# A change to a kernel

A Trainium2 kernel in raw Bass. Each change is traced through the code before it is run; then its result is given, and at the end why.

## The inputs

From the reference program:

~~~python
D_MODEL = 2048
BATCH = 1
SEQ = 256
DEPTH = 1
N_META = 16
D_MIX = D_MODEL
D_SC = D_MIX // 2
D_CF = D_MIX - D_SC
SC_WIDTH = 3
CF_WIDTH = 31
D_IN = 3 * D_SC + 2 * D_CF
D_FF = 5632
FFN_RES_SCALE = 0.5
EPS = 1e-6
kernel_name = "hymba_parallel_shortconv_conformer_macaron"
_drawn_inputs = setup_inputs
def setup_inputs(seed: int = 0) -> dict:
    key = jax.random.key(seed)
    ks = jax.random.split(key, 24)
    f32 = jnp.float32
    nrm = lambda k, shape, scale: (jax.random.normal(k, shape, f32) * scale).astype(f32)
    gain = lambda k, shape: 1.0 + 0.05 * jax.random.normal(k, shape, f32)
    L = DEPTH
    return {
        "x": jax.random.normal(ks[0], (BATCH, SEQ, D_MODEL), f32),
        "meta_tokens": nrm(ks[1], (N_META, D_MODEL), 1.0),
        "ffn1_norm": gain(ks[2], (L, D_MODEL)),
        "ffn1_w_gate": nrm(ks[3], (L, D_MODEL, D_FF), D_MODEL ** -0.5),
        "ffn1_w_up": nrm(ks[4], (L, D_MODEL, D_FF), D_MODEL ** -0.5),
        "ffn1_w_down": nrm(ks[5], (L, D_FF, D_MODEL), D_FF ** -0.5),
        "mix_norm": gain(ks[6], (L, D_MODEL)),
        "w_in": nrm(ks[7], (L, D_MODEL, D_IN), D_MODEL ** -0.5),
        "b_in": nrm(ks[8], (L, D_IN), 0.02),
        "conv_sc_w": nrm(ks[9], (L, SC_WIDTH, D_SC), SC_WIDTH ** -0.5),
        "conv_cf_w": nrm(ks[10], (L, CF_WIDTH, D_CF), CF_WIDTH ** -0.5),
        "conv_cf_b": nrm(ks[11], (L, D_CF), 0.02),
        "ln_cf_g": gain(ks[12], (L, D_CF)),
        "ln_cf_b": nrm(ks[13], (L, D_CF), 0.02),
        "w_out": nrm(ks[14], (L, D_MIX, D_MODEL), D_MIX ** -0.5),
        "ffn2_norm": gain(ks[15], (L, D_MODEL)),
        "ffn2_w_gate": nrm(ks[16], (L, D_MODEL, D_FF), D_MODEL ** -0.5),
        "ffn2_w_up": nrm(ks[17], (L, D_MODEL, D_FF), D_MODEL ** -0.5),
        "ffn2_w_down": nrm(ks[18], (L, D_FF, D_MODEL), D_FF ** -0.5),
        "final_norm": gain(ks[19], (D_MODEL,)),
    }
def setup_inputs(seed=0):
    import zlib
    import numpy as np
    out = dict(_drawn_inputs(seed))
    spreads = {}
    factors = {'b_in': 2.828, 'conv_cf_b': 4.561, 'ln_cf_g': 2.959, 'ln_cf_b': 8.0, 'ffn2_norm': 3.503}
    for name, (base, spread) in spreads.items():
        noise = np.random.default_rng([zlib.crc32(name.encode()), seed]).standard_normal(out[name].shape)
        drawn = base * np.exp(spread * noise) if base else spread * noise
        out[name] = __import__('jax').numpy.asarray(drawn.astype(out[name].dtype))
    for name, factor in factors.items():
        out[name] = (out[name] * factor).astype(out[name].dtype)
    return out
~~~

## The kernel

This version passes the check below. Parts that the changes do not touch are left out, as marked.

~~~python
from contextlib import ExitStack
import concourse.bass as bass
from concourse import mybir
ALU = mybir.AluOpType
ACT = mybir.ActivationFunctionType
F32 = mybir.dt.float32
F32R = mybir.dt.float32r
P = 128
EPS = 1e-6
BLOCK = 1024
RING = 4
BANK = 512
SET = 4
def build(nc, x, meta_tokens, ffn1_norm, ffn1_w_gate, ffn1_w_up, ffn1_w_down, mix_norm, w_in, b_in,
          conv_sc_w, conv_cf_w, conv_cf_b, ln_cf_g, ln_cf_b, w_out,
          ffn2_norm, ffn2_w_gate, ffn2_w_up, ffn2_w_down, final_norm, out):
    D = x.shape[2]
    SEQ = x.shape[1]
    META = meta_tokens.shape[0]
    T = META + SEQ
    FF = ffn1_w_gate.shape[2]
    KD = D // P
    KF = FF // P
    DS = conv_sc_w.shape[2]
    KS = DS // P
    SCW = conv_sc_w.shape[1]
    CFW = conv_cf_w.shape[1]
    PAD = CFW - 1 - META
    HALVES = SEQ // P
# ... lines 30 to 36 left out
    N_DOWN = KF // 2
    N_B = KD // 2
# ... lines 39 to 42 left out
    block0, group0, n_groups, n_blocks = {}, {}, {}, {}
# ... lines 44 to 49 left out
    before = {b[0]: a[0] for a, b in zip(sizes, sizes[1:])}
    with ExitStack() as ctx:
        def sb(name, shape, dt=F32):
            return ctx.enter_context(nc.sbuf_tensor(name, shape, dt))
# ... lines 54 to 70 stand in the diff
        sq_sum = step[:, 0, :]
        rstd = sb("rstd", [P, T])
        tok = sb("tok", [P, 4, HALVES])
        tok_sums = sb("tok_sums", [P, HALVES, G_D])
        t12 = sb("t12", [P, 4, T])
        t1, t2 = t12[:, 0:2, :], t12[:, 2:4, :]
        res = sb("res", [P, KD, T])
        par = sb("par", [P, 4, P])
        ident = sb("ident", [P, P])
        ones = sb("ones", [P, P])
        ones_r = sb("ones_r", [P, P], F32R)
        x_sums, meta_sum = tok[:, 0:3, :].rearrange("p s h -> p h s"), tok[:, 3, 0:1]
        def at(name, offset, shape, dt=F32):
# ... lines 84 to 144 stand in the diff
        cs = at("cs", mix_at + 5 * KS * tile_bytes, [P, KS, SEQ])
        zc = at("zc", mix_at + 6 * KS * tile_bytes, [P, KS, SEQ])
        z = at("z", mix_at + 7 * KS * tile_bytes, [P, KS, PAD + T])
        ln_at = mix_at + 7 * KS * tile_bytes + 4 * KS * (PAD + T)
# ... lines 149 to 159 left out
        for name, _, n in rows0:
            row0[name] = used
            used += n
        row0["sc_w"] = used
        n_rows = [used + SCW * KS, b_in.shape[1] // P, P, CFW * KS - P]
        def param(name, i):
# ... lines 166 to 171 stand in the diff
            row = k * KS + c
            return par[:, 2 + row // P, row % P:row % P + 1]
        raw_loaded = [sem(f"raw_loaded{i}") for i in range(RING)]
        hi_ready = sem("hi_ready")
        lo_ready = sem("lo_ready")
        block_used = sem("block_used")
        emptied = sem("emptied")
# ... lines 179 to 181 left out
        first_hi, first_lo, x_squared = sem("first_hi"), sem("first_lo"), sem("x_squared")
# ... lines 183 to 187 left out
        gain_of = {"start": "ffn1", "down1": "mix", "out_cf": "ffn2"}
        xhi_ready, xlo_ready, sq_ready, sum_ready, stats_done, var_ready, sd_ready, newton = (
            {n: sem(f"{what}_{n}") for n in gain_of}
            for what in ("xhi_ready", "xlo_ready", "sq_ready", "sum_ready", "stats_done", "var_ready",
                         "sd_ready", "newton"))
        silu_ready, prod_ready, ahi_ready, alo_ready = (
            {n: sem(f"{what}_{n}") for n in ("gu1", "gu2")}
            for what in ("silu_ready", "prod_ready", "ahi_ready", "alo_ready"))
# ... lines 196 to 205 left out
        ysc_ready, ysc_hi, ysc_lo = sem("ysc_ready"), sem("ysc_hi"), sem("ysc_lo")
        ln_mean_done, ln_mu_set, centred = sem("ln_mean_done"), sem("ln_mu_set"), sem("centred")
        ln_sq, ln_var_sum, ln_var_done = sem("ln_sq"), sem("ln_var_sum"), sem("ln_var_done")
        ln_folded, gain_halved = sem("ln_folded"), sem("gain_halved")
        ln_var, ln_sd, ln_newton, normed = sem("ln_var"), sem("ln_sd"), sem("ln_newton"), sem("normed")
        ycf_ready, ycf_hi, ycf_lo = sem("ycf_ready"), sem("ycf_hi"), sem("ycf_lo")
# ... lines 212 to 217 stand in the diff
        def slot(phase, g, i):
            return (n_blocks[phase] * g + i) % RING if isinstance(g, int) else i % RING
        def turn(phase, g, i):
            if isinstance(g, int):
# ... lines 222 to 250 left out
            if n > 1:
                body(n - 1, 1)
        width = {"gu1": T, "down1": T, "ag": T, "cv": NEAR, "b": SEQ, "out_sc": SEQ, "out_cf": SEQ,
# ... lines 254 to 259 stand in the diff
                  "b": [2, 2, 0, 1, 1, 2, 2, 2] * G_B,
                  "out_sc": [0, 0, 0, 3, 4, 2]}
# ... lines 262 to 273 left out
        HALF_BLOCK = slice(0, 2), slice(2, 4)
        block = ctx.enter_context(nc.Block())
        @block.sync
        def _(sp):
# ... lines 278 to 282 left out
            def load_x(i):
                cols = slice(i * (D // 4), (i + 1) * (D // 4))
                sp.dma_start(x_tok[:, :, cols],
                             x[0, :, cols].rearrange("(h p) d -> p h d", p=P)).then_inc(x_loaded[i], 16)
            def load_first(src):
                dst = raw[0][:, :].rearrange("p (c n) -> p c n", c=4)
# ... lines 289 to 293 left out
            def load(phase, g, i, src, n):
                ahead, s = before_block(phase, g, i), slot(phase, g, i)
                if not isinstance(ahead, int) or ahead >= RING:
                    sp.wait_ge(lo_ready, ahead - (RING - 1))
# ... lines 298 to 312 stand in the diff
                            load(phase, g, i, src, 256)
                over_groups(sp, phase, body)
            def single(phase, w, first_row):
                rows = w.rearrange("(k c p) n -> k p c n", c=2, p=P)
# ... lines 317 to 366 left out
        def _(pe):
# ... lines 368 to 395 left out
            pe.transpose(ps[:, 3, 0:KD], gain_rows[:, :], ident[0:KD, 0:KD]).then_inc(gain_turned, 1)
# ... lines 397 to 399 left out
            for h in range(HALVES):
                m = pe.transpose(ps[:, 7, h * P:(h + 1) * P], m_rows[:, h, :], ident[:, :])
# ... lines 402 to 407 stand in the diff
                pe.matmul(dst, w_high, act_low, start=False, stop=False)
                return pe.matmul(dst, w_low, act_high, start=False, stop=last)
            def start_group(phase, g):
                if phase != "gu1" or not isinstance(g, int) or g > 0:
                    pe.wait_ge(emptied, banks_before(phase, g) - SET)
# ... lines 413 to 421 left out
            def paired(phase, norm):
                toks = tokens(phase)
                def body(g, parity):
                    first_group = isinstance(g, int) and g == 0
# ... lines 426 to 430 left out
                    for i in range(n_blocks[phase]):
                        s = slot(phase, g, i)
                        opening = norm == "start" and first_group
                        if opening and i == 0:
                            pe.wait_ge(first_lo, 1)
                        else:
                            start_block(phase, g, i)
# ... lines 438 to 474 stand in the diff
                for i in range(n_blocks[phase]):
                    s = slot(phase, g, i) if isinstance(g, int) else (n_blocks[phase] * parity + i) % RING
                    start_block(phase, g, i)
                    if ready is not None and isinstance(g, int) and g == 0:
                        pe.wait_ge(ready, per_block(i))
                    w_hi, w_lo = block_weights(phase, g, i)
                    for j in range(SET):
                        for c in range(2):
                            k = 2 * i + c
                            cols = slice(j * P, (j + 1) * P)
# ... lines 485 to 490 left out
            def last_group(g):
# ... lines 492 to 495 left out
                def half_block(i, h):
                        s = slot("down2", g, i)
                        toks = slice(h * P, (h + 1) * P)
                        dst = ps[:, HALVES * g + h, :]
# ... lines 500 to 509 stand in the diff
                    start_block("down2", g, i)
                    if g == 0:
                        pe.wait_ge(alo_ready["gu2"], i + 1)
# ... lines 513 to 537 left out
            def layernorm_sums(b):
# ... lines 539 to 543 left out
                if b == 10:
                    pe.wait_ge(sum_low, nth_sum["ln_var"])
                    pe.wait_ge(emptied, banks_before("out_sc", 2))
                    sum_over_partitions(ps[:, SET, SEQ:2 * SEQ], slice(0, SEQ)).then_inc(ln_var_done, 1)
                    pe.wait_ge(ln_var_done, 1)
                if b == 7:
                    pe.wait_ge(ln_mu_set, 1)
                if b == 11:
# ... lines 552 to 562 stand in the diff
                             ysc_lo, lambda i: i + 1, layernorm_sums)
            for g in range(G_D):
                single_group("out_cf", g, g % 2, y_hi, y_lo, KS, slice(0, SEQ), KS,
# ... lines 566 to 570 left out
        def _(act):
            act.dma_start(gain_rows[0:KD, :], ffn1_norm[0].rearrange("(r p) -> r p", p=P)).then_inc(gain_loaded, 16)
            def high(phase, g, i):
# ... lines 574 to 576 left out
                if not isinstance(ahead, int) or ahead >= RING:
                    act.wait_ge(block_used, ahead - (RING - 1))
                act.activation(block_weights(phase, g, i)[0], raw_rows(phase, s), ACT.Copy).then_inc(hi_ready, 1)
# ... lines 580 to 588 stand in the diff
                    act.wait_ge(sum_ready[norm], t - 1)
                act.activation(sq[:, t % 2, toks], res[:, t, toks], ACT.Square).then_inc(sq_ready[norm], 1)
# ... lines 591 to 605 left out
            def root(norm, phase):
                act.wait_ge(var_ready[norm], 1)
                act.activation(step[:, 1, tokens(phase)], step[:, 0, tokens(phase)],
                               ACT.Sqrt).then_inc(sd_ready[norm], 1)
            def finish(now, phase, g, at_step):
                read = banks_before(phase, g) if phase else 0
# ... lines 612 to 623 stand in the diff
                        square("ag", phase, SET * g + j)
                if phase == "down2" and at_step == 0:
                    for h in range(HALVES):
                        token_squares(g, h)
                if phase == "out_cf" and at_step == 0:
                    for j in range(SET):
# ... lines 630 to 641 stand in the diff
                if phase == "cv" and at_step == 1:
                    for c in (2 * g, 2 * g + 1):
                        act.wait_ge(cv_ready, c + 1)
                        act.activation(cs[:, c, :], t2[:, c % 2, NEAR - SEQ - SCW + 1:NEAR - SCW + 1], ACT.Copy,
                                       scale=param("sc_w", c)).then_inc(sc_first, 1)
# ... lines 647 to 694 left out
                               accum_out=x_sums[:, h, half:half + 1]).then_inc(x_squared, 1)
            act.wait_ge(gain_turned, 1)
# ... lines 697 to 709 stand in the diff
            high("gu1", 0, 1)
            for q in range(1, 4):
                high("gu1", 0, 2 * q)
# ... lines 713 to 766 left out
            for cols in out_pieces[1:3]:
                act.activation(o_tok[:, 1, cols], o_tok[:, 1, cols], ACT.Copy,
                               scale=tok[:, 3, 1:2]).then_inc(o_scaled_s, 1)
# ... lines 770 to 773 left out
        def _(dve):
            dve.memset(ones[:, :], 1.0).then_inc(ones_set, 1)
            def low(phase, g, i):
                s = slot(phase, g, i)
                dve.wait_ge(hi_ready, before_block(phase, g, i) + 1)
                w_hi, w_lo = block_weights(phase, g, i)
                dve.tensor_tensor(w_lo, raw_rows(phase, s), w_hi.bitcast(F32),
# ... lines 781 to 791 stand in the diff
                dve.wait_ge(sum_high, 1 + nth_sum[n])
                dve.tensor_tensor(sum_lo[:, toks], total, sum_hi[:, toks].bitcast(F32),
                                  ALU.subtract).then_inc(sum_low, 1)
            def add_square(phase, norm, t):
                toks = tokens(phase)
# ... lines 797 to 812 left out
            def newton_step(dst, var, y, q, steps):
# ... lines 814 to 816 left out
                dve.tensor_tensor(q, q, y, ALU.mult).then_inc(steps, 1)
                dve.wait_ge(steps, 3)
                dve.tensor_scalar(q, q, -0.5, 1.5, ALU.mult, ALU.add).then_inc(steps, 1)
                dve.wait_ge(steps, 4)
                dve.tensor_tensor(dst, q, y, ALU.mult).then_inc(steps, 1)
# ... lines 822 to 827 stand in the diff
                bank = SET * ((g if isinstance(g, int) else parity_of[0]) % 2)
                w, toks = width[phase], tokens(phase)
                read = banks_before(phase, g)
                ended = before_block(phase, g, n_blocks[phase])
                if phase in ("gu1", "ag", "cv", "gu2"):
# ... lines 833 to 862 stand in the diff
                        dve.scalar_tensor_tensor(t2[:, j, 0:w], t2[:, j, 0:w], bias_in(2 * KS + c),
                                                 t1[:, j, 0:w], ALU.add, ALU.mult).then_inc(cv_ready, 1)
                if phase == "cv" and at_step == 2:
# ... lines 866 to 874 left out
                if phase == "b" and at_step == 0:
                    dve.wait_ge(block_used, ended)
                    for c in range(SET * g, SET * (g + 1), 2):
# ... lines 878 to 881 left out
                        for t in (c, c + 1):
                            dve.scalar_tensor_tensor(y_f[:, t, :], y_f[:, t, :], bias_in(t), cs[:, t, :],
                                                     ALU.add, ALU.mult).then_inc(ysc_ready, 1)
                    for c in range(SET * g, SET * (g + 1), 2):
                        dve.wait_ge(ysc_hi, c // 2 + 1)
                        dve.tensor_tensor(y_lo[:, c:c + 2, :], y_f[:, c:c + 2, :], y_hi[:, c:c + 2, :].bitcast(F32),
                                          ALU.subtract).then_inc(ysc_lo, 1)
# ... lines 889 to 899 stand in the diff
                            add_square("gu2", phase, SET * g + j)
                    if phase == "down1" and at_step:
# ... lines 902 to 904 left out
                if phase == "down2" and at_step == 0:
                    dve.wait_ge(block_used, ended)
                    for h in range(HALVES):
                        piece = o_tok[:, h, out_pieces[g]]
# ... lines 909 to 994 left out
            def copy_pair(q):
                dve.wait_ge(x_turned, 2 * q + 2)
                dve.tensor_copy(res[:, 2 * q:2 * q + 2, META:T],
                                ps[:, 4 + q % 3, :].rearrange("p (c t) -> p c t", c=2)).then_inc(emptied, 2)
            copy_pair(0)
            dve.wait_ge(meta_turned, 1)
            dve.tensor_copy(res[:, :, 0:META],
# ... lines 1002 to 1014 stand in the diff
            for q in range(1, 4):
                copy_pair(2 * q)
# ... lines 1017 to 1124 left out
~~~

## The check

Each version is built for the chip and then run in the instruction-level simulator with its race detector on. The run must end, and the outputs must be finite and agree with the reference within bounds. A version can fail by a data race, a semaphore race, a deadlock, NaN or inf, wrong values, a read of memory that it has not written, or a refusal by the build. The simulator fills memory that was never written with NaN and refuses most reads of bytes that still belong to an earlier tile.

## Change 1, to the kernel above

~~~diff
--- before.py
+++ after.py
@@ -54,17 +54,17 @@
         def sem(name):
             return ctx.enter_context(nc.semaphore(name))
         ps = ctx.enter_context(nc.psum_tensor("ps", [P, 2 * SET, BANK], F32))
-        ROW_BLOCK, BUFFER = T, 4 * T
-        sb("to_rows", [P, (192 - nc.sbuf_base) % 256 // 32 * 8])
+        BUFFER = 4 * T
+        sb("to_rows", [P, -nc.sbuf_base % 256 // 32 * 8])
         x_at = nc.sbuf_base
         sb("x_region", [P, 2 * KD * T])
         a_at = nc.sbuf_base
         sb("a_region", [P, 2 * KF * T])
-        gain1 = sb("gain1", [P, KD])
         raw = [sb(f"raw{i}", [P, BLOCK]) for i in range(RING)]
         w_at = nc.sbuf_base
         sb("w_region", [P, 2 * RING * BUFFER])
-        assert w_at % 256 == 0 and x_at % 256 == a_at % 256 == 192 and 4 * BUFFER % 256 == 0
+        gain1 = sb("gain1", [P, KD])
+        assert w_at % 256 == x_at % 256 == a_at % 256 == 0 and 4 * BUFFER % 256 == 0
         sq_at = nc.sbuf_base
         sq = sb("sq", [P, 2, T])
         step = sb("step", [P, 2, T])
@@ -84,61 +84,60 @@
             return nc.alloc_sbuf_tensor_at(name, shape, dt, offset=offset)
         sum_hi = at("sum_hi", sq_at, [P, T], F32R)
         sum_lo = at("sum_lo", sq_at + 4 * T, [P, T], F32R)
-        x_hi = at("x_hi", x_at, [P, KD, T], F32R)
-        x_lo = at("x_lo", x_at + 4 * KD * T, [P, KD, T], F32R)
-        x2_hi = at("x2_hi", x_at + 0, [P, KD, SEQ], F32R)
-        x2_lo = at("x2_lo", x_at + 0 + 4 * KD * SEQ, [P, KD, SEQ], F32R)
-        def weights(name, rows, pitch, shift):
+        x_rows = at("x_rows", x_at, [P, KD, 2 * T], F32R)
+        x2_hi = at("x2_hi", x_at + 192, [P, KD, SEQ], F32R)
+        x2_lo = at("x2_lo", x_at + 192 + 4 * KD * SEQ, [P, KD, SEQ], F32R)
+        HIGH_SEQ, HIGH_META = slice(0, SEQ), slice(SEQ, T)
+        LOW_META, LOW_SEQ = slice(T, T + META), slice(T + META, 2 * T)
+        def weights(name, rows, pitch, shift, low_shift=None):
             n = BLOCK // rows
-            lead = shift(0) % 32 // 4
-            both = [[at(f"{name}_{part}{s}", w_at + 4 * (BUFFER * (RING * b + s) - lead) + shift(s),
-                        [P, rows, pitch], F32R)[:, :, lead:lead + n] for s in range(RING)]
-                    for b, part in enumerate(("hi", "lo"))]
-            assert all(shift(s) + 4 * ((rows - 1) * pitch + n) <= 4 * BUFFER for s in range(RING))
+            both = [[at(f"{name}_{part}{s}", w_at + 4 * BUFFER * (RING * b + s) + by, [P, rows, pitch], F32R)[:, :, 0:n]
+                     for s in range(RING)]
+                    for b, part, by in ((0, "hi", shift), (1, "lo", shift if low_shift is None else low_shift))]
+            assert max(shift, low_shift or 0) + 4 * ((rows - 1) * pitch + n) <= 4 * BUFFER
             return both
         NEAR = SEQ + -(-(SCW - 1) // 4) * 4
-        w_rows = weights("w_rows", 4, ROW_BLOCK, lambda s: 0)
-        w_class = [weights(f"w_class{q}_", 4, 256, lambda s: 256 // 4 * q) for q in range(4)]
-        w_same = [weights(f"w_same{q}_", 2, BANK, lambda s: 256 // 4 * q) for q in range(4)]
-        w_kept = [weights(f"w_kept{q}_", 2, BANK, lambda s: 256 // 4 * q + 4 * META) for q in range(4)]
-        w_next = {q: weights(f"w_next{q}_", 2, BANK + META, lambda s: 256 // 4 * q) for q in (0, 2)}
-        down_rows = []
-        for q in (0, 2):
-            up, down = list(range(q, KF, 4)), list(range(q + 1, KF, 4))[::-1]
-            turn_at = up + down
-            down_rows += [tuple(sorted(turn_at[t:t + 2])) for t in range(0, len(turn_at), 2)]
-        assert sorted(k for pair in down_rows for k in pair) == list(range(KF))
-        assert all(b - a in (1, 4) for a, b in down_rows)
-        b_rows = [(k, k + 4) for q in range(4) for k in (q, q + 8)]
-        assert len(b_rows) == N_B
+        w_wide = weights("w_wide", 4, 256, 0)
+        w_plain = weights("w_plain", 2, BANK, 0)
+        w_class = [weights(f"w_class{q}_", 4, 256, 64 + 128 * q) for q in range(2)]
+        w_pair = [weights(f"w_pair{q}_", 2, BANK, 64 + 128 * q) for q in range(2)]
+        w_kept = [weights(f"w_kept{q}_", 2, BANK, 64 + 128 * q, 64 + 128 * (1 - q)) for q in range(2)]
+        def two_apart(n):
+            return [(k, k + 2) for first in range(0, n, 4) for k in (first, first + 1)]
+        down_rows, b_rows = two_apart(KF), two_apart(KD)
+        assert len(down_rows) == N_DOWN and len(b_rows) == N_B
+        def in_order(phase, g):
+            return phase not in ("gu1", "ag", "cv") or phase in ("gu1", "ag") and isinstance(g, int) and g == 0
+        def row_of(phase, g, i, c):
+            if in_order(phase, g):
+                return 4 * (i // 2) + c
+            q = i // 2
+            return 8 * (q // 2) + q % 2 + 2 * c
         def block_weights(phase, g, i):
             s = slot(phase, g, i)
-            if phase in ("gu1", "ag"):
-                both = w_rows if isinstance(g, int) and g == 0 else w_class[i // 2]
+            if phase in ("gu1", "ag", "cv"):
+                both = w_class[0 if in_order(phase, g) else i // 2 % 2]
             elif phase == "down1":
-                a, b = down_rows[i]
-                both = w_same[a % 4] if b == a + 4 else w_next[a % 4]
+                both = w_pair[down_rows[i][0] % 2]
             elif phase == "b":
-                both = w_kept[b_rows[i][0] % 4]
+                both = w_kept[b_rows[i][0] % 2]
             else:
-                both = w_class[0] if phase in ("cv", "gu2") else w_same[0]
+                both = w_wide if phase == "gu2" else w_plain
             return both[0][s], both[1][s]
         def raw_rows(phase, s):
             return raw[s][:, :].rearrange("p (c n) -> p c n", c=4 if phase in ("gu1", "ag", "cv", "gu2") else 2)
         o_tok = at("o_tok", x_at, [P, HALVES, D])
         gain_tok = at("gain_tok", x_at + 4 * HALVES * D, [P, D])
         sq_tok = at("sq_tok", x_at + 4 * (HALVES + 1) * D, [P, HALVES, BANK])
-        a1_hi = at("a_hi", a_at, [P, KF, T], F32R)
-        a1_lo = at("a_lo", a_at + 4 * KF * T, [P, KF, T], F32R)
-        a2_both = at("a2_both", a_at + 64, [P, 2, KF, SEQ], F32R)
-        a_of = {"gu1": (a1_hi, a1_lo),
-                "gu2": (a2_both[:, 0, :, :], a2_both[:, 1, :, :])}
+        a_rows = at("a_rows", a_at, [P, KF, 2 * T], F32R)
+        a2_both = at("a2_both", a_at, [P, 2, KF, SEQ], F32R)
+        a2_hi, a2_lo = a2_both[:, 0, :, :], a2_both[:, 1, :, :]
         x_tok = at("x_tok", a_at, [P, HALVES, D])
         m_rows = at("m_rows", a_at + 4 * HALVES * D, [P, HALVES, P])
         par_rows = at("par_rows", a_at + 4 * (HALVES + 1) * D, [P, 4, P])
         gain_rows = at("gain_rows", a_at + 4 * (HALVES + 1) * D + 16 * P, [KD, P])
         tile_bytes = 4 * SEQ
-        mix_at = a_at + 0
+        mix_at = a_at + 192
         y_both = at("y_both", mix_at, [P, 2, 2 * KS, SEQ], F32R)
         y_hi, y_lo = y_both[:, 0, :, :], y_both[:, 1, :, :]
         y_f = at("y_f", mix_at + 4 * KS * tile_bytes, [P, KS, SEQ])
@@ -166,6 +165,8 @@
             if name == "ffn1":
                 return gain1[:, i:i + 1]
             return par[:, 0, row0[name] + i:row0[name] + i + 1]
+        meta_piece = par[:, 1, P - SET * META:P].rearrange("p (s t) -> p s t", t=META)
+        assert n_rows[1] <= P - SET * META
         def bias_in(i):
             return par[:, 1, i:i + 1]
         def cf_tap(k, c):
@@ -212,6 +213,8 @@
         o_scaled, o_scaled_s, stored = sem("o_scaled"), sem("o_scaled_s"), sem("stored")
         sums_begun = sem("sums_begun")
         ident_doubled = sem("ident_doubled")
+        meta_added, meta_scaled, meta_whole = ({n: sem(f"{what}_{n}") for n in ("gu1", "down1", "ag", "cv")}
+                                               for what in ("meta_added", "meta_scaled", "meta_whole"))
         res_turned, res_copied, res_added = sem("res_turned"), sem("res_copied"), sem("res_added")
         def before_block(phase, g, i):
             return block0[phase] + i + n_blocks[phase] * g
@@ -254,6 +257,13 @@
                  "gu2": SEQ, "down2": SEQ}
         def tokens(phase):
             return slice(T - width[phase], T)
+        in_rows = {"gu1": T - SEQ, "down1": T - SEQ, "ag": T - SEQ, "cv": NEAR - SEQ}
+        LAST_META = META + T
+        def wanted(phase):
+            return slice(META, META + width[phase]) if phase in in_rows else slice(0, width[phase])
+        def meta_pieces(phase, bank):
+            e = in_rows[phase]
+            return bass.AP(ps, bank * BANK, [[2 * SET * BANK, P], [BANK, SET], [1, e], [LAST_META, 2]])
         STEPS = CFW - 1
         spread = {"ag": [0] * (N_GU + 5) + [2, 3, 2] + [2, 2, 2, 1, 2, 2, 3, 2] * (G_MIX - 2),
                   "cv": [2, 2, 1, 1, 0, 2, 2, 2] * G_MIX,
@@ -298,15 +308,15 @@
                 sp.dma_start(raw[s][:, :].rearrange("p (c n) -> p c n", n=n), src).then_inc(raw_loaded[s], 16)
             def paired(phase, wa, wb, col_a, col_b):
                 rows = [w.rearrange("(q c p) n -> q p c n", c=4, p=P) for w in (wa, wb)]
-                every_fourth = [w.rearrange("(c q p) n -> q p c n", q=4, p=P) for w in (wa, wb)]
+                every_second = [w.rearrange("(e c q p) n -> e q p c n", c=4, q=2, p=P) for w in (wa, wb)]
                 def body(g, parity):
                     for i in range(n_blocks[phase]):
                         if phase == "gu1" and isinstance(g, int) and g == 0:
                             for q in {0: (0,), 2: (1,), 4: (2, 3)}.get(i, ()):
                                 load_x(q)
-                        apart = phase in ("gu1", "ag") and not (isinstance(g, int) and g == 0)
-                        src = (every_fourth if apart else rows)[i % 2][
-                            i // 2, :, :, bass.ds(g * 256 + (col_a, col_b)[i % 2], 256)]
+                        cols = bass.ds(g * 256 + (col_a, col_b)[i % 2], 256)
+                        src = (rows[i % 2][i // 2, :, :, cols] if in_order(phase, g)
+                               else every_second[i % 2][i // 2 // 2, i // 2 % 2, :, :, cols])
                         if phase == "gu1" and isinstance(g, int) and g == 0 and i == 0:
                             load_first(src)
                         else:
@@ -402,6 +412,14 @@
             m.then_inc(meta_turned, 1)
             turn_pair(1)
             keep_warm(4)
+            def product_of_rows(phase, bank, w_high, w_low, row, first, last):
+                e = in_rows[phase]
+                seq = slice(e + META, e + META + SEQ)
+                pe.matmul(ps[:, bank, seq], w_high, row[:, HIGH_SEQ], start=first, stop=False, skip_group_check=True)
+                pe.matmul(ps[:, bank, 0:seq.stop], w_high, row[:, T - e:2 * T], start=False, stop=False,
+                          skip_group_check=True)
+                return pe.matmul(ps[:, bank, seq.start:seq.stop + META], w_low, row[:, 0:T], start=False, stop=last,
+                                 skip_group_check=True)
             def product(bank, n, w_high, w_low, act_high, act_low, first, last):
                 dst = ps[:, bank, 0:n]
                 pe.matmul(dst, w_high, act_high, start=first, stop=False)
@@ -438,37 +456,43 @@
                         w_hi, w_lo = block_weights(phase, g, i)
                         for j, c in ([(j, c) for j in range(2) for c in range(4)] if phase in ("cv", "gu2")
                                      else [(j, c) for c in range(4) for j in range(2)]):
-                                k = i // 2 + 4 * c if phase in ("gu1", "ag") and not first_group else 4 * (i // 2) + c
+                                k = row_of(phase, g, i, c)
                                 if norm and first_group and i % 2 == 0 and j == 0:
-                                    pe.wait_ge(xlo_ready[norm], k + 1)
+                                    pe.wait_ge(xlo_ready[norm], (1 if phase == "gu2" else 2) * (k + 1))
                                 if opening and i == 0 and c == 2 and j == 0:
                                     start_block(phase, g, i)
                                 cols = slice(j * P, (j + 1) * P)
                                 bank = SET * parity + 2 * (i % 2) + j
-                                moving = ((x2_hi[:, k, :], x2_lo[:, k, :]) if phase == "gu2"
-                                          else (x_hi[:, k, toks], x_lo[:, k, toks]))
-                                m = product(bank, width[phase], w_hi[:, c, cols], w_lo[:, c, cols],
-                                            *moving, k == 0, k == KD - 1)
+                                first, last = i < 2 and c == 0, i >= n_blocks[phase] - 2 and c == 3
+                                if phase == "gu2":
+                                    m = product(bank, SEQ, w_hi[:, c, cols], w_lo[:, c, cols],
+                                                x2_hi[:, k, :], x2_lo[:, k, :], first, last)
+                                else:
+                                    m = product_of_rows(phase, bank, w_hi[:, c, cols], w_lo[:, c, cols],
+                                                        x_rows[:, k, :], first, last)
                         m.then_inc(block_used, 1)
                         if norm and first_group and i == (6 if norm == "start" else 3):
                             square_sums(norm, phase)
                         if norm == "start" and first_group:
                             start_between(i)
                 over_groups(pe, phase, body)
-            def pairs_group(phase, g, row_pairs, high, low):
-                toks = tokens(phase)
+            def pairs_group(phase, g, row_pairs, rows):
                 start_group(phase, g)
-                for i, rows in enumerate(row_pairs):
+                for i, pair in enumerate(row_pairs):
                     start_block(phase, g, i)
                     if phase == "down1" and g == 0:
-                        pe.wait_ge(alo_ready["gu1"], max(max(pair) for pair in down_rows[:i + 1]) // 2 + 1)
+                        pe.wait_ge(alo_ready["gu1"], 2 * (pair[1] // 2 + 1))
                     w_hi, w_lo = block_weights(phase, g, i)
-                    for c, k in enumerate(rows):
+                    for c, k in enumerate(pair):
                         for j in range(SET):
                             cols = slice(j * P, (j + 1) * P)
-                            m = product(SET * (g % 2) + j, width[phase], w_hi[:, c, cols], w_lo[:, c, cols],
-                                        high[:, k, toks], low[:, k, toks], i == 0 and c == 0,
-                                        i == len(row_pairs) - 1 and c == 1)
+                            bank, first, last = SET * (g % 2) + j, i == 0 and c == 0, i == len(row_pairs) - 1 and c == 1
+                            if phase == "b":
+                                m = product(bank, SEQ, w_hi[:, c, cols], w_lo[:, c, cols],
+                                            rows[:, k, HIGH_SEQ], rows[:, k, LOW_SEQ], first, last)
+                            else:
+                                m = product_of_rows(phase, bank, w_hi[:, c, cols], w_lo[:, c, cols],
+                                                    rows[:, k, :], first, last)
                     m.then_inc(block_used, 1)
             def single_group(phase, g, parity, high, low, first_k, toks, n_k, ready, per_block, extra=None):
                 start_group(phase, g)
@@ -500,10 +524,9 @@
                         for c in range(2):
                             k = 2 * i + c
                             w_high, w_low = (w[:, c, :] for w in block_weights("down2", g, i))
-                            a_hi, a_lo = a_of["gu2"]
-                            pe.matmul(dst, a_hi[:, k, toks], w_high, start=k == 0, stop=False)
-                            pe.matmul(dst, a_lo[:, k, toks], w_high, start=False, stop=False)
-                            m = pe.matmul(dst, a_hi[:, k, toks], w_low, start=False, stop=k == KF - 1)
+                            pe.matmul(dst, a2_hi[:, k, toks], w_high, start=k == 0, stop=False)
+                            pe.matmul(dst, a2_lo[:, k, toks], w_high, start=False, stop=False)
+                            m = pe.matmul(dst, a2_hi[:, k, toks], w_low, start=False, stop=k == KF - 1)
                         return m
                 split = N_DOWN - RING if g == G_D - 1 else N_DOWN
                 for i in range(split):
@@ -552,11 +575,11 @@
                     pe.wait_ge(ln_var, 1)
             paired("gu1", "start")
             for g in range(G_D):
-                pairs_group("down1", g, down_rows, a1_hi, a1_lo)
+                pairs_group("down1", g, down_rows, a_rows)
             paired("ag", "down1")
             paired("cv", None)
             for g in range(G_B):
-                pairs_group("b", g, b_rows, x_hi, x_lo)
+                pairs_group("b", g, b_rows, x_rows)
             pe.wait_ge(block_used, block0["out_sc"])
             for g in range(G_D):
                 single_group("out_sc", g, g % 2, y_hi, y_lo, 0, slice(0, SEQ), KS,
@@ -580,9 +603,16 @@
             def operand(phase, norm, t):
                 toks = tokens(phase)
                 act.wait_ge(emptied, 2 * (t // 2) + 2 if norm == "start" else banks_before(norm, 0) + t + 1)
-                dst = x2_hi[:, t, :] if phase == "gu2" else x_hi[:, t, toks]
-                act.activation(dst, res[:, t, toks], ACT.Copy,
-                               scale=param(gain_of[norm], t)).then_inc(xhi_ready[norm], 1)
+                if phase == "gu2":
+                    act.activation(x2_hi[:, t, :], res[:, t, toks], ACT.Copy,
+                                   scale=param(gain_of[norm], t)).then_inc(xhi_ready[norm], 1)
+                else:
+                    act.activation(x_rows[:, t, HIGH_SEQ], res[:, t, META:T], ACT.Copy,
+                                   scale=param(gain_of[norm], t)).then_inc(xhi_ready[norm], 1)
+                    if norm == "down1":
+                        act.wait_ge(meta_whole["down1"], t // SET + 1)
+                    act.activation(x_rows[:, t, HIGH_META], res[:, t, 0:META], ACT.Copy,
+                                   scale=param(gain_of[norm], t)).then_inc(xhi_ready[norm], 1)
             def square(phase, norm, t):
                 toks = tokens(phase)
                 if t >= 2:
@@ -612,12 +642,21 @@
                 if phase in ("gu1", "gu2"):
                     w = width[phase]
                     if at_step == 0:
-                        act.wait_ge(emptied, read + 2)
+                        if phase == "gu1":
+                            act.wait_ge(meta_whole[phase], g + 1)
+                        else:
+                            act.wait_ge(emptied, read + 2)
                         act.activation(t1[:, :, 0:w], t1[:, :, 0:w], ACT.Silu).then_inc(silu_ready[phase], 1)
                     if at_step == 1:
                         act.wait_ge(prod_ready[phase], g + 1)
-                        act.activation(a_of[phase][0][:, bass.ds(2 * g, 2), 0:w], t2[:, :, 0:w],
-                                       ACT.Copy).then_inc(ahi_ready[phase], 1)
+                        pair = bass.ds(2 * g, 2)
+                        if phase == "gu2":
+                            act.activation(a2_hi[:, pair, :], t2[:, :, 0:w], ACT.Copy).then_inc(ahi_ready[phase], 1)
+                        else:
+                            act.activation(a_rows[:, pair, HIGH_SEQ], t2[:, :, META:T],
+                                           ACT.Copy).then_inc(ahi_ready[phase], 1)
+                            act.activation(a_rows[:, pair, HIGH_META], t2[:, :, 0:META],
+                                           ACT.Copy).then_inc(ahi_ready[phase], 1)
                 if phase == "down1" and at_step < 2:
                     for j in (0, 1) if at_step == 0 else (2, 3):
                         operand("ag", phase, SET * g + j)
@@ -630,12 +669,12 @@
                         operand("gu2", phase, SET * g + j)
                         square("gu2", phase, SET * g + j)
                 if phase == "ag" and at_step == 0:
-                    act.wait_ge(emptied, read + 4)
+                    act.wait_ge(meta_whole[phase], g + 1)
                     for j in range(2):
                         act.activation(t2[:, j, :], t2[:, j, :], ACT.Sigmoid,
                                        bias=bias_in(4 * KS + 2 * g + j)).then_inc(sig_ready, 1)
                 if phase == "cv" and at_step == 0:
-                    act.wait_ge(emptied, read + 2)
+                    act.wait_ge(meta_whole[phase], g + 1)
                     for j in range(2):
                         act.activation(t1[:, j, 0:NEAR], t1[:, j, 0:NEAR], ACT.Identity,
                                        bias=bias_in(KS + 2 * g + j)).then_inc(c_ready, 1)
@@ -697,13 +736,13 @@
             act.activation(gain1[:, :], ps[:, 3, 0:KD], ACT.Copy).then_inc(gain_ready, 1)
             act.wait_ge(gain_ready, 1)
             act.wait_ge(first_loaded[0], 16)
-            act.activation(w_rows[0][0][:, HALF_BLOCK[0], :], raw_rows("gu1", 0)[:, HALF_BLOCK[0], :],
+            act.activation(w_class[0][0][0][:, HALF_BLOCK[0], :], raw_rows("gu1", 0)[:, HALF_BLOCK[0], :],
                            ACT.Copy).then_inc(first_hi, 1)
             act.wait_ge(meta_ready, 1)
             for t in (0, 1):
                 operand("gu1", "start", t)
             act.wait_ge(first_loaded[1], 16)
-            act.activation(w_rows[0][0][:, HALF_BLOCK[1], :], raw_rows("gu1", 0)[:, HALF_BLOCK[1], :],
+            act.activation(w_class[0][0][0][:, HALF_BLOCK[1], :], raw_rows("gu1", 0)[:, HALF_BLOCK[1], :],
                            ACT.Copy).then_inc(hi_ready, 1)
             for t in (2, 3):
                 operand("gu1", "start", t)
@@ -781,11 +820,19 @@
                                   ALU.subtract).then_inc(lo_ready, 1)
             def operand(phase, norm, t):
                 toks = tokens(phase)
-                dve.wait_ge(xhi_ready[norm], t + 1)
-                high, low_part = ((x2_hi[:, t, :], x2_lo[:, t, :]) if phase == "gu2"
-                                  else (x_hi[:, t, toks], x_lo[:, t, toks]))
-                dve.scalar_tensor_tensor(low_part, res[:, t, toks], param(gain_of[norm], t),
-                                         high.bitcast(F32), ALU.mult,
+                if phase == "gu2":
+                    dve.wait_ge(xhi_ready[norm], t + 1)
+                    dve.scalar_tensor_tensor(x2_lo[:, t, :], res[:, t, toks], param(gain_of[norm], t),
+                                             x2_hi[:, t, :].bitcast(F32), ALU.mult,
+                                             ALU.subtract).then_inc(xlo_ready[norm], 1)
+                    return
+                dve.wait_ge(xhi_ready[norm], 2 * t + 1)
+                dve.scalar_tensor_tensor(x_rows[:, t, LOW_SEQ], res[:, t, META:T], param(gain_of[norm], t),
+                                         x_rows[:, t, HIGH_SEQ].bitcast(F32), ALU.mult,
+                                         ALU.subtract).then_inc(xlo_ready[norm], 1)
+                dve.wait_ge(xhi_ready[norm], 2 * t + 2)
+                dve.scalar_tensor_tensor(x_rows[:, t, LOW_META], res[:, t, 0:META], param(gain_of[norm], t),
+                                         x_rows[:, t, HIGH_META].bitcast(F32), ALU.mult,
                                          ALU.subtract).then_inc(xlo_ready[norm], 1)
             def split_sum(total, toks, n):
                 dve.tensor_copy(sum_hi[:, toks], total).then_inc(sum_high, 1)
@@ -822,6 +869,9 @@
                 dve.wait_ge(steps, 5)
             def over_two(row, w, n=2):
                 return row.unsqueeze(1).broadcast_to([P, n, w])
+            def add_meta_pieces(phase, bank):
+                dve.tensor_reduce(meta_piece[:, :, 0:in_rows[phase]], meta_pieces(phase, bank), mybir.AxisListType.X,
+                                  ALU.add).then_inc(meta_added[phase], 1)
             def finish(phase, g, at_step):
                 if not phase:
                     return
@@ -833,30 +883,54 @@
                     if at_step == 0:
                         factor = over_two(rstd[:, toks], w)
                         dve.wait_ge(block_used, ended)
-                        dve.tensor_tensor(t1[:, :, 0:w], ps[:, bank:bank + 2, 0:w], factor,
+                        if phase in in_rows:
+                            add_meta_pieces(phase, bank)
+                        dve.tensor_tensor(t1[:, :, 0:w], ps[:, bank:bank + 2, wanted(phase)], factor,
                                           ALU.mult).then_inc(emptied, 2)
-                        dve.tensor_tensor(t2[:, :, 0:w], ps[:, bank + 2:bank + 4, 0:w], factor,
+                        dve.tensor_tensor(t2[:, :, 0:w], ps[:, bank + 2:bank + 4, wanted(phase)], factor,
                                           ALU.mult).then_inc(emptied, 2)
+                        if phase in in_rows:
+                            e = in_rows[phase]
+                            piece = meta_piece[:, :, 0:e]
+                            dve.wait_ge(meta_added[phase], g + 1)
+                            dve.tensor_tensor(piece, piece, over_two(rstd[:, toks.start:toks.start + e], e, SET),
+                                              ALU.mult).then_inc(meta_scaled[phase], 1)
+                            dve.wait_ge(meta_scaled[phase], g + 1)
+                            dve.wait_ge(emptied, read + 4)
+                            dve.tensor_tensor(t12[:, :, 0:e], t12[:, :, 0:e], piece,
+                                              ALU.add).then_inc(meta_whole[phase], 1)
                 if phase in ("gu1", "gu2"):
                     if at_step == 1:
                         dve.wait_ge(silu_ready[phase], g + 1)
-                        dve.wait_ge(emptied, read + 4)
+                        if phase == "gu1":
+                            dve.wait_ge(meta_whole[phase], g + 1)
+                        else:
+                            dve.wait_ge(emptied, read + 4)
                         dve.tensor_tensor(t2[:, :, 0:w], t1[:, :, 0:w], t2[:, :, 0:w],
                                           ALU.mult).then_inc(prod_ready[phase], 1)
                     if at_step == 2:
-                        dve.wait_ge(ahi_ready[phase], g + 1)
                         pair = bass.ds(2 * g, 2)
-                        dve.tensor_tensor(a_of[phase][1][:, pair, 0:w], t2[:, :, 0:w], a_of[phase][0][:, pair, 0:w].bitcast(F32),
-                                          ALU.subtract).then_inc(alo_ready[phase], 1)
+                        if phase == "gu2":
+                            dve.wait_ge(ahi_ready[phase], g + 1)
+                            dve.tensor_tensor(a2_lo[:, pair, :], t2[:, :, 0:w], a2_hi[:, pair, :].bitcast(F32),
+                                              ALU.subtract).then_inc(alo_ready[phase], 1)
+                        else:
+                            dve.wait_ge(ahi_ready[phase], 2 * g + 2)
+                            dve.tensor_tensor(a_rows[:, pair, LOW_SEQ], t2[:, :, META:T],
+                                              a_rows[:, pair, HIGH_SEQ].bitcast(F32),
+                                              ALU.subtract).then_inc(alo_ready[phase], 1)
+                            dve.tensor_tensor(a_rows[:, pair, LOW_META], t2[:, :, 0:META],
+                                              a_rows[:, pair, HIGH_META].bitcast(F32),
+                                              ALU.subtract).then_inc(alo_ready[phase], 1)
                 if phase == "ag" and at_step == 1:
-                    dve.wait_ge(emptied, read + 4)
+                    dve.wait_ge(meta_whole[phase], g + 1)
                     for j in range(2):
                         c = 2 * g + j
                         dve.wait_ge(sig_ready, c + 1)
                         dve.scalar_tensor_tensor(z[:, c, PAD:PAD + T], t1[:, j, :], bias_in(3 * KS + c),
                                                  t2[:, j, :], ALU.add, ALU.mult).then_inc(z_ready, 1)
                 if phase == "cv" and at_step == 1:
-                    dve.wait_ge(emptied, read + 4)
+                    dve.wait_ge(meta_whole[phase], g + 1)
                     for j in range(2):
                         c = 2 * g + j
                         dve.wait_ge(c_ready, c + 1)
@@ -889,11 +963,20 @@
                 if phase in ("down1", "out_sc", "out_cf"):
                     if at_step == 0:
                         dve.wait_ge(block_used, ended)
+                        if phase == "down1":
+                            add_meta_pieces(phase, bank)
                         for j in range(SET):
                             t = SET * g + j
-                            dve.scalar_tensor_tensor(res[:, t, toks], ps[:, bank + j, 0:w],
+                            dve.scalar_tensor_tensor(res[:, t, toks], ps[:, bank + j, wanted(phase)],
                                                      0.5 if phase == "down1" else 1.0, res[:, t, toks],
                                                      ALU.mult, ALU.add).then_inc(emptied, 1)
+                        if phase == "down1":
+                            tiles = slice(SET * g, SET * (g + 1))
+                            dve.wait_ge(meta_added[phase], g + 1)
+                            dve.wait_ge(emptied, read + SET)
+                            dve.scalar_tensor_tensor(res[:, tiles, 0:META], meta_piece[:, :, :], 0.5,
+                                                     res[:, tiles, 0:META], ALU.mult,
+                                                     ALU.add).then_inc(meta_whole[phase], 1)
                     if phase == "out_cf" and at_step == 1:
                         for j in range(SET):
                             operand("gu2", phase, SET * g + j)
@@ -1002,13 +1085,13 @@
                             ps[:, 7, 0:HALVES * P].rearrange("p (c t) -> p c t", t=META)).then_inc(meta_ready, 1)
             copy_pair(1)
             dve.wait_ge(first_hi, 1)
-            dve.tensor_tensor(w_rows[1][0][:, HALF_BLOCK[0], :], raw_rows("gu1", 0)[:, HALF_BLOCK[0], :],
-                              w_rows[0][0][:, HALF_BLOCK[0], :].bitcast(F32), ALU.subtract).then_inc(first_lo, 1)
+            dve.tensor_tensor(w_class[0][1][0][:, HALF_BLOCK[0], :], raw_rows("gu1", 0)[:, HALF_BLOCK[0], :],
+                              w_class[0][0][0][:, HALF_BLOCK[0], :].bitcast(F32), ALU.subtract).then_inc(first_lo, 1)
             for t in (0, 1):
                 operand("gu1", "start", t)
             dve.wait_ge(hi_ready, 1)
-            dve.tensor_tensor(w_rows[1][0][:, HALF_BLOCK[1], :], raw_rows("gu1", 0)[:, HALF_BLOCK[1], :],
-                              w_rows[0][0][:, HALF_BLOCK[1], :].bitcast(F32), ALU.subtract).then_inc(lo_ready, 1)
+            dve.tensor_tensor(w_class[0][1][0][:, HALF_BLOCK[1], :], raw_rows("gu1", 0)[:, HALF_BLOCK[1], :],
+                              w_class[0][0][0][:, HALF_BLOCK[1], :].bitcast(F32), ALU.subtract).then_inc(lo_ready, 1)
             for t in (2, 3):
                 operand("gu1", "start", t)
             low("gu1", 0, 1)
~~~

### Trace

1. Hunks in order.
- Region hunk: `to_rows` padding, `gain1` moved behind `w_region`, new alignment assert.
- `at` hunk: `x_rows` [P,16,544], `a_rows` [P,44,544], `x2_*`, `a2_both`, `mix_at`, weight views, `two_apart`, `in_order`, `row_of`, `block_weights`.
- `meta_piece` in `par[:, 1, 64:128]`.
- Twelve semaphores: `meta_added`, `meta_scaled`, `meta_whole`.
- `in_rows`, `wanted`, `meta_pieces` (PSUM columns).
- SP `paired`: `every_second`.
- PE: `product_of_rows`, `paired`, `pairs_group`, `down2`, calls.
- ACT: `operand`, `finish`, prologue names.
- DVE: `operand`, `add_meta_pieces`, `finish`, prologue names.

2. Space and alignment. T=272, BUFFER=1088 floats=4352 B=17*256. `x_region` is 34816 B (136*256), `a_region` 95744 B (374*256), raw 16384 B, `w_region` 34816 B. A start at 0 mod 256 therefore keeps `a_at` and `w_at` at 0, and the assert holds. The bytes after `to_rows` are 34816+95744+16384+34816=181760, then gain1 64, sq 2176, step 2176, rstd 1088, tok 32, tok_sums 32, t12 4352, res 17408, par 2048, and ident, ones, ones_r 1536: 212672. With the start rounded to 256 the total is 212928, under 208 KiB = 212992. The rounded start exceeds 256 only if the base does, and then the old layout (at least 448 + 212672) would pass that limit too. A base already at 0 mod 256 would give a zero-width `to_rows`; the initial base is not printed.

3. Do the weight views stay in their slots? The largest shift is 192: 192+4*(3*256+256)=4288 ≤ 4352. For the pair views, 192+4*(512+512)=4288. `w_kept` shifts hi and lo oppositely, by 64 or 192. Each view stays within its own slot, so the ring waits on `block_used` and `lo_ready` still cover it.

4. Overlays. `x2_*` ends at 192+32768=32960 of 34816. `a2_both` is 90112 of 95744. The mix layout keeps its relative offsets. `par_rows`, at byte 24576 of `a_region`, now falls under `a_rows` tiles 11 and 12, written by gu1 group 5; before it fell under tiles 22 to 24. Its transposes are left out. If they stand in the PE stream before group 5 ends, the DVE wait `block_used, ended` orders them.

5. Which columns does `product_of_rows` fill? A row is high seq 0:256, high meta 256:272, low meta 272:288, low seq 288:544. For gu1 e=16 and seq=32:288. The first matmul writes 32:288. The second moves `row[:, 256:544]`, 288 columns, into 0:288: high meta to 0:16, low meta to 16:32, low seq to 32:288. The third sends `row[:, 0:272]` to 32:304: high seq to 32:288, high meta to 288:304. All three terms meet over the sequence columns.

6. For cv NEAR=260, e=4, seq=20:276. The second matmul moves `row[:, 268:544]` into 0:276: last four high meta to 0:4, low meta to 4:20, low seq to 20:276. The third writes 20:292, and its last four meta columns are 288:292. `meta_pieces` takes 0:4 and 288:292, and `wanted` is 16:276, whose 16:20 holds the last four low metas. In gu1 the pieces are 0:16 and 288:304, and `wanted` is 16:288. Both phases line up.

7. Could columns 0:32 or 288:304 add onto stale data? `start=first` stands only on the first matmul, which covers 32:288. The Trainium skill's PSUM page says this flag clears the written bits of the whole 2 KiB bank in the written quadrants, and that later matmuls overwrite where a bit is clear. So both margins are overwritten at the first k and accumulated afterwards. All three carry `skip_group_check=True`, which fits their differing ranges. Closed.

8. `first = i < 2 and c == 0` fires at i=0 for banks 0 and 1 and at i=1 for banks 2 and 3 (plus SET on odd parity). `last` is i=6,7 with c=3. `row_of` with i//2=0,1,2,3 gives {0,2,4,6}, {1,3,5,7}, {8,..,14}, {9,..,15}. The load rearrange gives k=8e+2c+q with e=i//2//2 and q=i//2%2, the same rows. cv is never in order on SP, PE or the weight views alike.

9. `two_apart(44)` gives (0,2),(1,3),...,(41,43): 22 pairs; for 16 it gives 8. The SP loader for these pairs is left out; earlier pairs had gaps of 1 and 4, so it had to cope with varying gaps in down1. For b it cannot be seen.

10. Operand counts. ACT adds two to `xhi_ready` per tile. DVE waits for 2t+1 and 2t+2 and adds two to `xlo_ready`. PE waits for 2*(k+1), or k+1 in gu2. Tile 0 needs 2 and tile 15 needs 32. For down1, `alo_ready` gains two per gu1 group: pair (0,2) waits for 4 (group 1) and (41,43) waits for 44, the total of 22 groups. No wait is out of reach.

11. Is `res[:, t, 0:META]` read too early in down1? DVE writes all of `res[:, t, toks]`, incrementing `emptied`, waits for `read + SET` and `meta_added`, then adds `meta_piece` and increments `meta_whole`. ACT reads META:T after `emptied`, a range disjoint from the late write, and waits for `meta_whole` before 0:META. DVE reads low meta only after xhi 2t+2. In `start`, `act.wait_ge(meta_ready, 1)` comes first. Ordered.

12. gu1, ag and cv finish. DVE reduces four banks after `block_used, ended`, writes t1 and t2, waits for `meta_added`, scales, waits for `meta_scaled` and `emptied`, adds into `t12[:, :, 0:e]`. The ACT Silu, Sigmoid and Identity all wait for `meta_whole`. rstd slice: cv uses 12:16, gu1 0:16. The next reduce into `meta_piece` follows waits on ACT results that depended on `meta_whole`. No cycle arises, since these DVE waits rest on DVE's own earlier increments.

13. Does PE refill the banks before the reduce has read them? The reduce does not increment `emptied`, but it precedes the instructions that do. The PSUM page calls the VectorE queue strict FIFO, and the VectorE page says the next operation normally starts after the pipe empties, though not if it is not held. The reads come ahead of longer reads of the same banks, so the later `emptied` increments cover them unless the detector demands a direct increment.

14. Operands. The reduce input is [P,4,e,2] from PSUM, partition step 4096 (one row of `ps`), fp32, one PSUM input, output [P,4,e] in SBUF. Matmul widths 288, 276, 272 and 256 are below 512 and inside one bank. `meta_piece` columns 64:128 lie clear of 40 bias columns. The copies into `par` are left out; one late and full-width would clash, and nothing printed shows it.

15. a operands: ACT writes high seq and high meta from t2, DVE waits for 2g+2, writes both lows. The next t2 write follows on DVE, so ACT has finished. The prologue uses `w_class[0]`, matching `in_order` at g=0.

16. No printed line yields a fault. The riskiest access is the read of margin columns 0:e and 288:288+e; it is closed by `start=first` clearing the whole bank and by the second and third matmuls writing those columns. Residual risk sits in the unseen pair loader, `par` copies and the starting base. The forecast is a pass.

Verdict before the run: it passes the check (chance of passing: 80 in 100).

### Result

The version passed the check. It also gave the right result on a Trainium2 chip.

## Why change 1 passed

A near version failed with a data race:

~~~text
RaceCondition: Single-core race (core 0)
READ(t12) without proper synchronization with prior op WRITE(t12) which is Activation instruction #58, but this READ is only synchronized with Activation instructions through #56.
Prior Instruction I-9255 : ACT Activation wait:S[emptied]>=18 out=[dt.float32@t12_set:[[1088, 128], [1, 544]]] in=[dt.float32@t12_set:[[1088, 128], [1, 544]], 0, 1, 0] func=ActivationFunctionType.Silu  update:S[silu_ready_gu1]++1
[cut]
~~~

From that version to this one (the hunks that bear on the fault; 3 others are left out):

~~~diff
--- before.py
+++ after.py
@@ -643,5 +643,8 @@
                     w = width[phase]
                     if at_step == 0:
-                        act.wait_ge(emptied, read + 2)
+                        if phase == "gu1":
+                            act.wait_ge(meta_whole[phase], g + 1)
+                        else:
+                            act.wait_ge(emptied, read + 2)
                         act.activation(t1[:, :, 0:w], t1[:, :, 0:w], ACT.Silu).then_inc(silu_ready[phase], 1)
                     if at_step == 1:
@@ -667,10 +670,10 @@
                         square("gu2", phase, SET * g + j)
                 if phase == "ag" and at_step == 0:
-                    act.wait_ge(emptied, read + 4)
+                    act.wait_ge(meta_whole[phase], g + 1)
                     for j in range(2):
                         act.activation(t2[:, j, :], t2[:, j, :], ACT.Sigmoid,
                                        bias=bias_in(4 * KS + 2 * g + j)).then_inc(sig_ready, 1)
                 if phase == "cv" and at_step == 0:
-                    act.wait_ge(emptied, read + 2)
+                    act.wait_ge(meta_whole[phase], g + 1)
                     for j in range(2):
                         act.activation(t1[:, j, 0:NEAR], t1[:, j, 0:NEAR], ACT.Identity,
~~~

The easiest place to break is the late repair of `t12`. DVE writes `t1` and `t2`, adding 2 to `emptied` each time. Only after waiting for `meta_added`, `meta_scaled` and `emptied, read + 4` does it read and rewrite `t12[:, :, 0:e]` with the meta pieces. Since `t1` and `t2` are halves of `t12`, a count of `emptied` does not show that the first e columns are final.

The near version started Silu at `act.wait_ge(emptied, read + 2)`. The message prints that ACT instruction with `S[emptied]>=18`, writing 544 elements per partition in place, which is 2 times 272, all of `t1`. Its racing READ(t12) is likely DVE's add of `piece`, because nothing orders that add with Silu. The cut message does not print the reader.

Now Silu waits for `meta_whole[phase], g + 1`, which the add itself increments. The Sigmoid, which waited for `read + 4`, and the cv Identity, which waited for `read + 2`, had the same gap and have the same wait now; their races were not run.

The rule comes from the message and the code: an in-place consumer must be ordered after the last writer of the columns it touches, here by a wait on `meta_whole`. The values hold because `start=first` clears the bank's written bits (skill page on PSUM), so the margin columns begin afresh.

The trace in hindsight. The forecast was right. Step 12 decided it: it puts Silu, Sigmoid and Identity behind `meta_whole`, the wait the near version lacked. Step 16 ranks the PSUM margins as riskiest, while the near run broke at `t12`.

Step 4 is false in "tiles 11 and 12, written by gu1 group 5": group g writes tiles 2g and 2g+1, so group 5 writes 10 and 11, and group 6 writes 12.

The passing build and run settle the doubts over the starting base and zero-width `to_rows` (step 2), the pair loader (step 9), the bank reuse after the reduce (step 13) and the copies into `par` (step 14). Steps 4, 9 and 14 rested partly on left-out lines.

To carry over. When a change adds a later patch to columns of a buffer already announced as written, check that each reader or in-place writer of those columns on another engine waits on the patch's own semaphore or on work ordered after the patch, not only on the earlier count.
